# A change to a kernel

A Trainium2 kernel in raw Bass. Each change is traced through the code before it is run; then its result is given, and at the end why.

## The inputs

From the reference program:

~~~python
D_MODEL = 2048
BATCH = 1
SEQ = 256
DEPTH = 2
GRID_W = 64
CTX_LEN = 256
ROPE_THETA = 10000.0
Q_BLOCK = 128
LN_EPS = 1e-6
RMS_EPS = 1e-6
A_HEADS = 8
A_Q_LORA = 768
A_KV_LORA = 512
A_NOPE = 128
A_ROPE = 64
A_V = 128
A_SCALE = (A_NOPE + A_ROPE) ** -0.5
B_HEADS = 8
B_KV_HEADS = 2
B_GROUP = B_HEADS // B_KV_HEADS
B_HEAD_DIM = 128
B_SCALE = B_HEAD_DIM ** -0.5
A_WIDTH = A_HEADS * A_V
B_WIDTH = B_HEADS * B_HEAD_DIM
ATTN_WIDTH = A_WIDTH + B_WIDTH
ATTN_IN = A_Q_LORA + A_KV_LORA + A_ROPE + B_WIDTH + 2 * B_KV_HEADS * B_HEAD_DIM + ATTN_WIDTH
C_EXPAND = 2
C_WIDTH = C_EXPAND * D_MODEL
C_GROUPS = 16
C_GROUP_DIM = C_WIDTH // C_GROUPS
N_EVEN = (DEPTH + 1) // 2
N_ODD = DEPTH // 2
DEEPNORM_ALPHA = (2.0 * DEPTH) ** 0.25
DEEPNORM_BETA = (8.0 * DEPTH) ** -0.25
DEPTH_2 = 1
MIX_WIDTH = D_MODEL
HEAD_DIM = 128
DELTA_WIDTH = MIX_WIDTH // 2
N_DELTA_HEADS = DELTA_WIDTH // HEAD_DIM
DILATED_WIDTH = MIX_WIDTH - DELTA_WIDTH
N_BRANCH = 3
ATTN_BLOCK = 128
def setup_inputs(seed=0):
    out = dict(first_inputs(seed))
    for name, value in second_inputs(seed + 1).items():
        if name != "x":
            out[name + "_2"] = value
    return out
def setup_inputs(seed=0):
    import zlib
    import numpy as np
    out = dict(_drawn_inputs(seed))
    spreads = {}
    factors = {'ctx': 8.0,
     'c_ctx': 4.612,
     'ada_b': 8.0,
     'w_in_attn': 2.682,
     'wq_b': 8.0,
     'q_lora_norm': 8.0,
     'kv_lora_norm': 8.0,
     'wkv_b': 3.773,
     'q_norm_b': 8.0,
     'k_norm_b': 8.0,
     'norm_mix_w_2': 3.936,
     'delta_norm_w_2': 6.729,
     'norm_ffn_w_2': 11.956,
     'norm_final_w_2': 7.927}
    for name, (base, spread) in spreads.items():
        noise = np.random.default_rng([zlib.crc32(name.encode()), seed]).standard_normal(out[name].shape)
        drawn = base * np.exp(spread * noise) if base else spread * noise
        out[name] = __import__('jax').numpy.asarray(drawn.astype(out[name].dtype))
    for name, factor in factors.items():
        out[name] = (out[name] * factor).astype(out[name].dtype)
    return out
~~~

## The kernel

This version passes the check below. Parts that the changes do not touch are left out, as marked.

~~~python
from contextlib import ExitStack
import itertools
import math
import numpy as np
import concourse.bass as bass
from concourse import mybir
F32 = mybir.dt.float32
F32R = mybir.dt.float32r
I32 = mybir.dt.int32
ALU = mybir.AluOpType
ACT = mybir.ActivationFunctionType
AX = mybir.AxisListType
D = 2048
KT = 16
T = 256
UNIT = 2048
SLOTS = 4
HIGH = 3
# ... lines 19 to 187 left out
LIN, UNITS, HEAD = plan()
# ... lines 189 to 237 left out
SPLIT = list(itertools.accumulate((L.split for L, _, _ in UNITS), initial=0))
HIGH_OF = [(SPLIT[u] % (4 if u < len(HEAD) - 4 else HIGH)) if UNITS[u][0].split else None for u in range(len(UNITS))]
# ... lines 240 to 245 left out
RAW_BEFORE, HIGH_BEFORE = before(RAW_OF), before(HIGH_OF)
# ... lines 247 to 281 left out
        before = self.holds.get(b)
# ... lines 283 to 338 left out
def program(nc, a, out, cmaps):
    with ExitStack() as ctx:
# ... lines 341 to 346 left out
        ctx.enter_context(nc.sbuf_tensor("slab", [128, SLAB], F32))
# ... lines 348 to 353 left out
        psum = [ctx.enter_context(nc.psum_tensor(f"bank{i}", [128, 512], F32)) for i in range(8)]
# ... lines 355 to 362 left out
        def ps(*name):
            return psum[banks.where[name]]
        def claim(e, ring, *name):
# ... lines 366 to 368 left out
            return psum[b]
# ... lines 370 to 394 left out
        W = Region(0, UNIT * (SLOTS + HIGH) + 32)
        raw = [W.place(UNIT) for _ in range(SLOTS)]
        high = [W.place(UNIT) for _ in range(HIGH)]
# ... lines 398 to 442 left out
        high.append((piece(R.base + R.at, UNIT, F32), piece(R.base + R.at, UNIT, F32R)))
# ... lines 444 to 491 left out
        Pt, rt = [R.take(4, T)], [R.take(512)]
        assert R.at <= mix_at + 8 * T
        R.at = mark1
        Pt.append(R.take(4, T))
        rt.append(R.take(512))
        abT = tmpM[0][0:32, 0:T]
        cos2, sin2 = cs[:, 0, :], cs[:, 1, :]
        m0 = cmaps["dil"][0]["mask00"][0]
        masks = [dc["all"][:, m0 + 512 * qt:m0 + 512 * qt + 512] for qt in range(2)]
        R.at = mark0
        ec = R.const("delta")
        z, qkv = R.take(8, T), R.take(24, T)
        cstage = R.take(4, 512)
        flat3 = lambda v: v.rearrange("p a b -> p (a b)")
        quads = lambda v: v.rearrange("p (a b) -> p a b", b=512)
        tri_at = R.at
        TT = R.take(32, 128)
        kt_at = R.at
        ktail = [R.take(8, 128)]
        ncum, necum, nbe = R.take(2, 2, 8), R.take(2, 2, 8), R.take(2, 8)
        VV, UU = (piece(R.base + o, 4096, F32)[:, :].rearrange("p (a b) -> p a b", a=32) for o in (0, KT * T))
        osum = mixed[:, 0:8, :]
        FF, VB = (piece(R.base + mix_at + o, 1024, F32)[:, :].rearrange("p (a b) -> p a b", a=32) for o in (0, 1024))
        tmpS = piece(R.base + kt_at, 256, F32)
        sqk = [qkv[:, 16 + i, :] for i in range(8)]
        sqo = [UU[:, 2 * i:2 * i + 2, :].rearrange("p a b -> p (a b)") for i in range(8)]
        sqq = [ktail[0].rearrange("p a b -> p (a b)")[:, T * i:T * i + T] for i in range(4)]
        sqq += [t[:, T * i:T * i + T] for t in tmpM for i in range(2)]
        gL, gY = quads(high[0][0][:, :]), quads(high[1][0][:, :])
        gG = [quads(high[2][0][:, :]), quads(flat3(TT)[:, 2048:4096])]
        rhs = [gL, quads(flat3(UU)[:, 0:2048])]
        vn = [gY, quads(flat3(VV)[:, 2048:4096])]
        qdec = [tmpM, [flat3(FF)[:, 512 * i:512 * i + 512] for i in range(2)]]
        Sd = [Sst, flat3(TT)[:, 0:1024].rearrange("p (a b) -> p a b", a=8)]
        ktail.append(flat3(TT)[:, 1024:2048].rearrange("p (a b) -> p a b", a=8))
        def mats(buf, dr, n):
            c, hf = GRP[dr][n]
            m = 16 * (1 - dr) + 4 * (2 * c + hf)
            return buf[:, m:m + 4, :]
        R.at = after_H
        (act, actlo), acthi = R.place(22, T), R.place(22, T)[1]
        cst = [R.take(512) for _ in range(4)]
        cvt = [R.take(512) for _ in range(4)]
        tmpX = [R.take(512) for _ in range(2)]
        n3 = {"B": R.take(4, 128)}
        sqsum = R.take(512)
        osb = [piece(R.base + KT * T + 512 * i, 512, F32)[:, :] for i in range(8)]
        two = lambda v: v.rearrange("p (a b) -> p a b", a=2)
        v4 = lambda v: v.rearrange("p (a b) -> p a b", a=4)
        b4 = lambda v: v.unsqueeze(1).to_broadcast([128, 4, 128])
        c4 = lambda v: v.unsqueeze(2).to_broadcast([128, 4, 128])
        rows128 = lambda v: v.unsqueeze(1).to_broadcast([128, 2, 128])
        cols128 = lambda v: v.unsqueeze(2).to_broadcast([128, 2, 128])
        rows = lambda v, n: v.unsqueeze(1).to_broadcast([128, n, T])
        rows2 = lambda v: v.unsqueeze(1).to_broadcast([128, 2, T])
        def same(v, t):
            return v.rearrange("p (a b) -> p b a", b=2)[:, t, :]
        def unit_view(buf, u):
            L, k0, k1 = UNITS[u]
            return buf[:, 0:(k1 - k0) * L.width]
        def unit_cut(buf, u):
            L, k0, k1 = UNITS[u]
            return unit_view(buf, u).rearrange("p (k c) -> p k c", k=k1 - k0)
        def first_unit(name):
            return LIN[name].us[0]
        att = [(h, qt) for h in list(range(8, 16)) + list(range(8)) for qt in range(2)]
        NATT = len(att)
        def sync_program(e):
            for u, (L, k0, k1) in enumerate(UNITS):
                if RAW_BEFORE[u] is not None:
                    e.wait_ge(*at("used", RAW_BEFORE[u]))
                src = a["units"][OFFSETS[u]:OFFSETS[u + 1]].rearrange("(p c) -> p c", p=128)
                e.dma_start(unit_view(raw[RAW_OF[u]][0], u), src).then_inc(*up(f"w_slot{RAW_OF[u]}", ("landed", u), by=16))
            for b in (3, 0, 1, 2):
                e.wait_ge(*at("stored row", b))
                e.dma_start(out[0, 0:128, b * 512:(b + 1) * 512], osb[b]).then_inc(*up("out_dma", ("out stored", 0), by=16))
            e.wait_ge(*at("out stored", 0))
        def mm(e, o, lhsT, rhs, start, stop):
            return e.matmul(o, lhsT, rhs, start=start, stop=stop, skip_group_check=True)
        def pe_settle(e, u):
# ... lines 572 to 579 stand in the diff
            e.wait_ge(*at("lo", u) if L.split else at("landed", u))
            if (name, n) in SETTLED:
                pe_settle(e, u)
            sets = [(q, x) for q, members in enumerate(L.groups) for x in range(len(members))]
            steps = [(kt, q, x) for kt in range(k0, k1) for q, x in sets]
            by_output = n == L.n - 1 and name in ENDS
            if by_output:
                for kt in range(k0, k1):
                    for step in (ready(kt) if ready is not None else []):
                        e.wait_ge(*at(*step))
                steps = [(kt, q, x) for q, x in sets for kt in range(k0, k1)]
            for kt, q, x in steps:
                i, m, off, cols = L.groups[q][x]
                if not by_output and q + x == 0:
                    for step in (ready(kt) if ready is not None else []):
                        e.wait_ge(*at(*step))
                if kt == 0 and x == 0:
                    held[q] = claim(e, LINS, "lin", name, q)
                o = held[q][0:m, off:off + cols]
                first, last = kt == 0 and x == 0, kt == L.kts - 1
                if L.split:
                    hi = unit_cut(high[HIGH_OF[u]][1], u)[:, kt - k0, :]
                    lo = unit_cut(raw[RAW_OF[u]][1], u)[:, kt - k0, :]
                    mm(e, o, *operands(kt, i, hi, 0), first, False)
                    mm(e, o, *operands(kt, i, hi, 1), False, False)
                    ins = mm(e, o, *operands(kt, i, lo, 0), False, last)
                else:
                    w = unit_cut(raw[RAW_OF[u]][0], u)[:, kt - k0, :]
                    ins = mm(e, o, *operands(kt, i, w), first, last)
                names = [("ps", "lin", name, q)] if last and x == len(L.groups[q]) - 1 else []
                if (kt, q, x) == steps[-1]:
                    names.append(("used", u))
                if names:
                    ins.then_inc(*up("pe_linear", *names))
            for blk in LATER_ENDS.get(u, []):
                pe_later_end(e, blk, u)
        def pe_linear(e, name, operands, ready=None, side=None, rate=1):
            held = {}
            for n in range(LIN[name].n):
                pe_unit(e, name, n, held, operands, ready)
                run_on(side, rate[n] if isinstance(rate, list) else rate)
        def pe_pair(e, names, operands, ready):
            held = ({}, {})
            for n in range(LIN[names[0]].n):
                for x, name in enumerate(names):
                    pe_unit(e, name, n, held[x], operands, ready)
        def pe_later_end(e, n, u):
            o = claim(e, SIDE if u < LIN[("oA", 0)].us[0] else SIDE[0:2], "later", n)
            e.wait_ge(*at("later summed", 8 * n + 7))
            turn_four(e, o, lambda j: acc[n % 2][:, j * 128:(j + 1) * 128], "pe_ada", ("ps", "later", n))
        def turn_four(e, o, src, sem_name, *names):
            for j in range(4):
                ins = e.transpose(o[:, j * 128:(j + 1) * 128], src(j), ident)
            return ins.then_inc(*up(sem_name, *names))
        srcs = [ct[:, 0, :], ct[:, 1, :], xt[:, 0, :], xt[:, 1, :]]
        def pe_turn_x(e, tt, g0):
            e.wait_ge(*at("const base"))
            e.wait_ge(*at("normed", tt))
            for g in (g0, g0 + 1):
                o = claim(e, LINS, "xh", tt, g)
                turn_four(e, o, lambda j: srcs[tt][:, (4 * g + j) * 128:(4 * g + j + 1) * 128], "pe_head", ("ps", "xh", tt, g))
        def pe_ada_unit(e, blk, n, held):
            u = LIN[("ada", blk)].us[n]
            w = unit_cut(raw[RAW_OF[u]][0], u)
            if n == 0:
                held[blk] = claim(e, SIDE, "ada", blk)
            e.wait_ge(*at("landed", u))
            for kt in range(4):
                ins = mm(e, held[blk][32 * kt:32 * kt + 32, :], c32[:, 4 * n + kt, :], w[:, kt, :], n == 0, n == 3)
            ins.then_inc(*up("pe_linear", ("used", u), *([("ps", "ada", blk)] if n == 3 else [])))
        def pe_ada_turn(e, blk):
            o = claim(e, SIDE, "adaT", blk)
            e.wait_ge(*at("const base"))
            e.wait_ge(*at("out", "ada", blk))
            for i in range(4):
                ins = mm(e, o[:, 2 * i:2 * i + 2], mrow[:, i * 128:(i + 1) * 128], C["twice"], i == 0, True)
            ins.then_inc(*up("pe_ada", ("ps", "adaT", blk)))
        def pe_head(e):
            held = {"cq": {}, "qb0": {}, "ckv": {}}
            e.wait_ge(*at("cv laid"))
# ... lines 660 to 1185 left out
        def act_hi(e, upto):
            for u in range(ahead_act[0], min(upto + 1, len(UNITS))):
                if UNITS[u][0].split:
# ... lines 1189 to 1191 left out
                    e.copy(unit_view(high[HIGH_OF[u]][1], u), unit_view(raw[RAW_OF[u]][0], u)).then_inc(*up("w_hi", ("hi", u)))
# ... lines 1193 to 1808 left out
        def dve_lo(e, upto):
            for u in range(ahead_dve[0], min(upto + 1, len(UNITS))):
                if UNITS[u][0].split:
                    e.wait_ge(*at("hi", u))
                    e.tensor_tensor(unit_view(raw[RAW_OF[u]][1], u), unit_view(raw[RAW_OF[u]][0], u),
                                    unit_view(high[HIGH_OF[u]][1], u).bitcast(F32), ALU.subtract).then_inc(*up("w_lo", ("lo", u)))
# ... lines 1815 to 2691 left out
~~~

## The check

Each version is built for the chip and then run in the instruction-level simulator with its race detector on. The run must end, and the outputs must be finite and agree with the reference within bounds. A version can fail by a data race, a semaphore race, a deadlock, NaN or inf, wrong values, a read of memory that it has not written, or a refusal by the build. The simulator fills memory that was never written with NaN and refuses most reads of bytes that still belong to an earlier tile.

## Change 1, to the kernel above

~~~diff
--- before.py
+++ after.py
@@ -572,8 +572,8 @@
             b = LINS[banks.turn.get(LINS, 0) % len(LINS)]
             if banks.holds.get(b) is not None:
                 e.wait_ge(*at("out", *banks.holds[b]))
-            w = unit_view(high[HIGH_OF[u]][1], u)
-            mm(e, psum[b][0:4, :], w[:, 0:4], w[:, 0:512], True, True)
+            w = unit_view(high[HIGH_OF[u]][0], u)
+            mm(e, psum[b][0:8, 0:T], w[:, 0:8], w[:, 0:T], True, True)
         def pe_unit(e, name, n, held, operands, ready=None):
             L = LIN[name]
             u, k0, k1 = L.us[n], L.cuts[n], L.cuts[n + 1]
~~~

### Trace

1. The diff has one hunk, in `pe_settle`. First line: `w` moves from `high[HIGH_OF[u]][1]` to `high[HIGH_OF[u]][0]`. Second line: the throwaway matmul moves from output `[0:4, :]` (4 x 512) with stationary `w[:, 0:4]` and moving `w[:, 0:512]`, to output `[0:8, 0:T]` with `w[:, 0:8]` and `w[:, 0:T]`, T = 256. It touches one high slot, one bank of ring `LINS`, and no semaphore increment. Both waits around it stay.

2. What is entry `[0]`? The appended slot reads `(piece(R.base + R.at, UNIT, F32), piece(R.base + R.at, UNIT, F32R))`: the same address and UNIT elements, F32 first and F32R second. The slots from `W.place(UNIT)` are used the same way: `quads(high[0][0][:, :])` takes the first as a working buffer, and `e.copy` writes the second. The body of `place` is left out, but these uses fix the order. Both dtypes are 4 bytes, so columns 0:256 name the same bytes in either view.

3. Shapes: stationary [128, 8], moving [128, 256], so the output is [8, 256]. `psum[b][0:8, 0:T]` is exactly that. In bytes, 256 x 4 = 1024 of a 2048-byte bank. K = 128, M = 8, N = 256 lie inside the array limits. Both operands come from one view, so the dtypes match: fp32 into an fp32 bank. Nothing has to be rounded for a plain fp32 operand, and the rounded bits that `e.copy` stores are ordinary fp32; `dve_lo` already reads them through `.bitcast(F32)`.

4. Are the bytes written before the read? `pe_unit` first runs `e.wait_ge(*at("lo", u) if L.split else at("landed", u))`, then calls `pe_settle(e, u)`. For a split unit, `dve_lo` waits on `("hi", u)` before the subtract that raises `("lo", u)`, so the copy over the whole `unit_view(high...)` is complete through that chain. The old slice 0:512 matched a 512-wide output, so every settled unit has at least 512 columns; 256 are covered. If a settled unit were unsplit, `HIGH_OF[u]` would be None and the old line would fail at indexing too, so every settled unit is split.

5. Could the slot be overwritten while the slower fp32 matmul still reads? The reuse wait in `act_hi` is left out. The release that it can use, `("used", u)`, is attached to the matmul where `(kt, q, x) == steps[-1]`, issued after the settle. The Trainium skill, on TensorE, states that matmuls start and complete in program order, so that release also covers the settle. The high slots that the settled units use behave alike.

6. Bank ownership: `b = LINS[banks.turn.get(LINS, 0) % len(LINS)]` is the bank that the ring hands out next, and `e.wait_ge(*at("out", *banks.holds[b]))` stands before the write whenever somebody held it. Rows 4 to 7 are new, but they belong to the same bank and the same quadrant 0:32, already covered by that wait. No reader on ACT or DVE can be active there.

7. Do the junk values or the written bits leak into the real sum? The settle has start True: it clears the bank in quadrant 0 and then sets bits on columns 0:255, where the old one set all 512. Take a linear claiming this bank at n = 0: the first member at kt = 0, x = 0 has `first` True, which clears the whole bank over its quadrants and overwrites. A member with x = 1 starts with False at its own `off`, finds clear bits and overwrites. At a middle kt every matmul adds onto its own data. At kt = L.kts - 1 nothing changes. Would rows 4:8 matter for a first member with small m? Clearing and setting go by quadrant, so 4 rows and 8 rows leave the same partitions marked, with fewer columns marked now. A transposing claimant such as `("xh", ...)` starts afresh through `e.transpose`.

8. Where the settle runs at a unit with n > 0, the bank peeked at is not one of `held`: its last holder has been waited out. Open partial sums in other banks are untouched, since the clear reaches one bank only.

9. Semaphores: the settle carries no `then_inc`, before or after, so every count from `up` and `at` stays. A longer fp32 matmul delays PE only; no new wait can close a cycle. The product is never read, so its precision affects no output, and its inputs are finite weights.

10. Weighing: the riskiest access is the F32 read of the high slot. It is closed by `e.wait_ge(*at("lo", u) ...)` ahead of it and by `("used", u)` on the later matmul. The bank write is closed by the `("out", ...)` wait and by `first` True on the next group. No fault is found, so a pass is expected; the remaining doubt lies in the left-out definitions of `SETTLED` and `place`.

Verdict before the run: it passes the check (chance of passing: 91 in 100).

### Result

The version read memory that it had not written, or went out of bounds.

~~~text
RuntimeError: Attempt to read data for sbuf tensor f_8192_2048_57 (id: 15) accessed memory that's potentially conflicting with
  - r_8192_2048_58 (line 352, 
~~~

## Trying a fix

The message reports a read of `f_8192_2048_57` (id 15) over bytes that potentially conflict with `r_8192_2048_58`; line 352 follows the latter and is cut. Four raw slots of UNIT = 2048 elements end at 4 * 2048 = 8192, so both names likely belong to the F32 and F32R tensors of `high[0]`. `act_hi` copies a unit into entry `[1]`, then `dve_lo` raises `lo`, then `pe_settle` reads entry `[0]`. The change's `[0]` thus names another tensor over bytes that the F32R tensor owns. Step 2's equal addresses do not make them one tensor, and no wait can help. The repair must read the tensor that was written while keeping plain fp32 operands: `[1]` with `.bitcast(F32)`, as `dve_lo` does. Writing through `[0]` instead would move the conflict to the readers of `[1]`: `dve_lo` and the real matmuls.

~~~diff
--- before.py
+++ after.py
@@ -573,5 +573,5 @@
             if banks.holds.get(b) is not None:
                 e.wait_ge(*at("out", *banks.holds[b]))
-            w = unit_view(high[HIGH_OF[u]][0], u)
+            w = unit_view(high[HIGH_OF[u]][1], u).bitcast(F32)
             mm(e, psum[b][0:8, 0:T], w[:, 0:8], w[:, 0:T], True, True)
         def pe_unit(e, name, n, held, operands, ready=None):
~~~

The read now goes through the F32R tensor that the copy wrote, and the bitcast keeps both operands F32, so the 8 by 256 matmul stays as the change set it. `dve_lo` already applies the same bitcast to the same view. No space, wait or count changes. The remaining risk is a second fault in the plain fp32 matmul or its smaller output that the first one hid; the bank wait and the next group's start make that unlikely. Chance of passing: 92 in 100.

The patched version passed the check.

The run confirms that reading through entry `[1]` with `.bitcast(F32)` satisfies the check; the patched version was not run on a chip. By the code the patch only quiets the check: address, bytes, waits and the 8 by 256 fp32 product stay as the change set them. It gives up only the entry `[0]` name. That the two message names are the two pieces of `high[0]` rests on left-out lines; the try calls it likely.

## Why change 1 failed

The deciding rule comes from the check and its refusal: bytes last written under one tensor belong to it, and most reads through another tensor laid over them are refused, whatever waits stand between. Before the change the settle read entry `[1]`, the piece that `act_hi` writes. On a chip both forms address the same SBUF bytes, which the `("lo", u)` wait orders after the copy, and the product is never read, so by the code only the checker objects; not run on a chip.

The trace in hindsight. The forecast was wrong. Step 2 noted the alias, then treated "the same bytes in either view" as sufficient. Step 4 asked only whether the bytes were written, not under which tensor.

The printed code showed the difference before the run: step 3 mentioned `dve_lo`, which needs an fp32 operand from the same slot and takes `unit_view(high[HIGH_OF[u]][1], u).bitcast(F32)` rather than entry `[0]`. Step 3 used that line as evidence that the type was harmless and missed what it says about the name. The patched version takes its operand in the same way.

Step 10 called the F32 read of the high slot the riskiest access, which was the right place, but closed it with waits; waits order accesses and do not change which tensor owns the bytes.

To carry over. When a change swaps one of two tensors laid over the same SBUF address for the other, check which of them the last writer used; a wait that orders the bytes does not satisfy the simulator's ownership check, while a bitcast of the written tensor does here.
